# A change to a kernel

A Trainium2 kernel in raw Bass. Each change is traced through the code before it is run; then its result is given, and at the end why.

## The inputs

From the reference program:

~~~python
D_MODEL = 2048
BATCH = 1
SEQ = 512
DEPTH = 2
DEC_BATCH = 8
DEC_SEQ = 4
PAST_LEN = 2048
PAGE_SIZE = 128
N_HEADS = 8
HEAD_DIM = 128
N_KV_HEADS = 2
ATT_W = N_HEADS * HEAD_DIM
KV_W = N_KV_HEADS * HEAD_DIM
N_IDX_HEADS = 16
IDX_DIM = 64
TOPK_MAX = 256
CONV_W = D_MODEL // 2
CONV_K = 31
ROPE_THETA = 500000.0
QBLOCK = 128
EPS = 1e-6
IN_WIDTHS = (ATT_W, KV_W, KV_W, N_IDX_HEADS * IDX_DIM, IDX_DIM, N_IDX_HEADS, ATT_W, 2 * CONV_W, CONV_W, 2 * D_MODEL)
N_IN = sum(IN_WIDTHS)
kernel_name = 'dsa_conformer_gated_hybrid_step'
F32 = jnp.float32
_drawn_inputs = setup_inputs
def setup_inputs(seed: int = 0) -> dict:
    key = jax.random.key(seed)
    ks = jax.random.split(key, 24)
    n_pages = PAST_LEN // PAGE_SIZE
    n_phys = (DEC_BATCH * n_pages * 5) // 4
    nrm = jax.random.normal
    page_table = jax.random.permutation(ks[8], n_phys)[:DEC_BATCH * n_pages].reshape(DEC_BATCH, n_pages).astype(jnp.int32)
    return {
        'x_prompt': nrm(ks[0], (BATCH, SEQ, D_MODEL), F32),
        'x_sample': nrm(ks[1], (DEC_BATCH, DEC_SEQ, D_MODEL), F32),
        'c_prompt': nrm(ks[2], (BATCH, D_MODEL), F32),
        'c_sample': nrm(ks[3], (DEC_BATCH, D_MODEL), F32),
        'cache_k': nrm(ks[4], (DEPTH, n_phys, PAGE_SIZE, N_KV_HEADS, HEAD_DIM), F32),
        'cache_v': nrm(ks[5], (DEPTH, n_phys, PAGE_SIZE, N_KV_HEADS, HEAD_DIM), F32),
        'cache_kidx': nrm(ks[6], (DEPTH, n_phys, PAGE_SIZE, IDX_DIM), F32),
        'state_conv': 0.5 * nrm(ks[7], (DEPTH, DEC_BATCH, CONV_K - 1, CONV_W), F32),
        'page_table': page_table,
        'norm_g': 1.0 + 0.02 * nrm(ks[9], (DEPTH, D_MODEL), F32),
        'w_ada': 0.5 * D_MODEL ** -0.5 * nrm(ks[10], (DEPTH, D_MODEL, 3 * D_MODEL), F32),
        'b_ada': 0.01 * nrm(ks[11], (DEPTH, 3 * D_MODEL), F32),
        'w_in': D_MODEL ** -0.5 * nrm(ks[12], (DEPTH, D_MODEL, N_IN), F32),
        'q_norm_g': 1.0 + 0.02 * nrm(ks[13], (DEPTH, HEAD_DIM), F32),
        'k_norm_g': 1.0 + 0.02 * nrm(ks[14], (DEPTH, HEAD_DIM), F32),
        'idx_k_norm_g': 1.0 + 0.02 * nrm(ks[15], (DEPTH, IDX_DIM), F32),
        'conv_w': CONV_K ** -0.5 * nrm(ks[16], (DEPTH, CONV_K, CONV_W), F32),
        'conv_b': 0.01 * nrm(ks[17], (DEPTH, CONV_W), F32),
        'conv_ln_g': 1.0 + 0.02 * nrm(ks[18], (DEPTH, CONV_W), F32),
        'conv_ln_b': 0.01 * nrm(ks[19], (DEPTH, CONV_W), F32),
        'w_attn_out': ATT_W ** -0.5 * nrm(ks[20], (DEPTH, ATT_W, D_MODEL), F32),
        'w_conv_out': CONV_W ** -0.5 * nrm(ks[21], (DEPTH, CONV_W, D_MODEL), F32),
        'w_out': D_MODEL ** -0.5 * nrm(ks[22], (DEPTH, D_MODEL, D_MODEL), F32),
    }
def setup_inputs(seed=0):
    import zlib
    import numpy as np
    out = dict(_drawn_inputs(seed))
    spreads = {}
    factors = {'cache_k': 4.664,
     'cache_v': 3.641,
     'cache_kidx': 3.973,
     'norm_g': 2.694,
     'b_ada': 3.951,
     'q_norm_g': 8.0,
     'k_norm_g': 2.905,
     'idx_k_norm_g': 2.765,
     'conv_b': 8.0,
     'conv_ln_g': 8.0,
     'conv_ln_b': 8.0}
    for name, (base, spread) in spreads.items():
        noise = np.random.default_rng([zlib.crc32(name.encode()), seed]).standard_normal(out[name].shape)
        drawn = base * np.exp(spread * noise) if base else spread * noise
        out[name] = __import__('jax').numpy.asarray(drawn.astype(out[name].dtype))
    for name, factor in factors.items():
        out[name] = (out[name] * factor).astype(out[name].dtype)
    return out
~~~

## The kernel

This version passes the check below. Parts that the changes do not touch are left out, as marked.

~~~python
from contextlib import ExitStack
import concourse.bass as bass
from concourse import mybir
F32 = mybir.dt.float32
F32R = mybir.dt.float32r
I32 = mybir.dt.int32
ACT = mybir.ActivationFunctionType
ALU = mybir.AluOpType
AX_X = mybir.AxisListType.X
ds = bass.ds
P = 128
DEPTH, DM, SEQ, SEQS, STEPS = 2, 2048, 512, 8, 4
NS = SEQS * STEPS
TOK = SEQ + NS
# ... lines 15 to 19 left out
HEADS, HD, KVH, IH, ID = 8, 128, 2, 16, 64
GROUP = HEADS // KVH
ATT, KVW, CW_, TAPS = HEADS * HD, KVH * HD, DM // 2, 31
HIST = TAPS - 1
# ... lines 24 to 29 left out
CT_ = CW_ // P
# ... lines 31 to 43 left out
R_NORM, R_BADA, R_QG, R_KG, R_IG, R_CB, R_LG, R_LB, N_PAR = 0, 16, 64, 65, 66, 67, 75, 83, 91
# ... lines 45 to 72 left out
        half = dim // 8
# ... lines 74 to 93 left out
    for par in range(2):
# ... lines 95 to 102 left out
def need(e, sem, value):
    if value > 0:
        e.wait_ge(sem, value)
# ... lines 106 to 124 left out
ADA_FIRST = 64
ADA_ALL = 192
ADA_IN_MG = 28
def ada_slot(d):
    if d < ADA_FIRST:
        return (d + 6) % 7
    x = d - ADA_FIRST
    return 4 + x % 3 if x < ADA_IN_MG else 4 + (x - ADA_IN_MG) % 8
def ada_sem(d):
    return ada_slot(d) % 8
def ada_landed_at(d):
    return 16 * sum(1 for x in range(d + 1) if ada_sem(x) == ada_sem(d))
# ... lines 137 to 144 stand in the diff
def ada_turns(n, i, half):
    p = 4 * (n - N_MG - 1) + i
    return [d // 4 for d in range(ada_by(p - 1), ada_by(p)) if d % 4 == 3] if p >= 1 and half == 1 else []
def ada_loads(n, i):
    p = 4 * (n - N_MG - 1) + i
    def begun(d):
        use = next(x for x in range(61) if d < ada_by(x + 1))
        return max(use - 2, 0, ADA_IN_MG if ada_slot(d) >= 7 else 0)
    return [d for d in range(ADA_FIRST, ADA_ALL) if begun(d) == p]
# ... lines 154 to 193 left out
def trunk_kernel(nc, x_prompt, x_sample, c_prompt, c_sample, cache_k, cache_v, cache_kidx, state_conv, page_table,
# ... lines 195 to 198 left out
    with ExitStack() as ctx:
# ... lines 200 to 205 left out
        bias_spill = nc.dram_tensor("bias_spill", [NS, NKEY], F32).ap()
        def at(word, name, shape, dt=F32):
            assert word % 8 == 0
            with ExitStack() as area:
                if word:
                    area.enter_context(nc.sbuf_tensor(f"gap_{name}", [P, word], F32))
                return area.enter_context(nc.sbuf_tensor(name, shape, dt))
# ... lines 213 to 220 left out
        par = at(27536, "par", [P, DEPTH, N_PAR])
        cw = at(27720, "cw", [P, DEPTH, CT_, TAPS])
# ... lines 223 to 230 left out
        C = 28904
# ... lines 232 to 245 left out
        conv = at(C + 16512, "conv", [P, CT_ + 1, TOK])
        us = at(C + 21408, "us", [P, 2, SEQS, HIST + STEPS])
        d_odd = at(C + 21952, "d_odd", [P, TOK])
        state_rows = at(C + 22496, "state_rows", [120, 2, 2, P])
# ... lines 250 to 256 stand in the diff
        ln_sq = at(C + 21408, "ln_sq", [P, 2, TOK])
        bias_p = at(C + 23008, "bias_p", [P, NPR])
# ... lines 259 to 307 left out
        x_rows = at(C, "x_rows", [P, 5, DM])
        c_rows = at(C + 10240, "c_rows", [9, DM])
        par_rows = at(C + 12288, "par_rows", [N_PAR, DEPTH, P])
        conv_rows = at(C + 12544, "conv_rows", [TAPS, DEPTH, CW_])
        acc = ctx.enter_context(nc.psum_tensor("acc", [P, 4, 512], F32))
        aux = ctx.enter_context(nc.psum_tensor("aux", [P, 4, 512], F32))
# ... lines 314 to 317 left out
        def samp(ap):
            return ap.rearrange("p (b t) -> p b t", t=STEPS)
# ... lines 320 to 324 left out
        names = """w_landed0 w_landed1 w_landed2 w_landed3 w_hi w_lo w_used m0_done acc0_free acc1_free
            tables_in params_in rows_in cs_in x_turned x_copied c_turned c_zeroed c_ready params_turned params_ready eps_set
            sq_ready ssq_added ssq_ps rstd_x hs_ready hs_hi h_lo h_mid h_hi x_kept0 x_kept1 x_kept2 x_kept3
            ada_landed0 ada_landed1 ada_landed2 ada_landed3 ada_landed4 ada_landed5 ada_landed6
            ada_landed7 ada_used ada_rowed mod_turned mod_done
# ... lines 330 to 336 stand in the diff
            v_landed0 v_landed1 v_landed2 v_landed3 pv_s o_done peaks_ps peaks_done part_exp part_done part_ps w_done attn_ps ao_s
            ag_done split_hi split_lo gcv_in gat_in merged m_hi_done m_lo_done x_old_in0 x_old_in1 x_new_done
            kx_staged kv_staged y_turned y_copied ys_copied y_stored0 y_stored1 dve""".split()
        sems = {n: ctx.enter_context(nc.semaphore(n)) for n in names}
        S = type("Sems", (), sems)
# ... lines 342 to 350 left out
        class Steps:
            def __init__(self, e, s):
                self.e, self.s, self.n = e, s, 0
            def then(self, ins):
                ins.then_inc(self.s, 1)
                self.n += 1
            def wait(self, back=0):
                need(self.e, self.s, self.n - back)
        @block.sync
        def _(sp):
# ... lines 361 to 409 left out
            def load_kx(l, b):
                if b < 2:
                    sp.wait_ge(S.diag_done, l + 1)
                    sp.wait_ge(S.dots_ready, 32 * l + 32)
                    sp.wait_ge(S.kx_staged, 16 * DEPTH * SEQS * PAGES)
# ... lines 415 to 420 left out
            def load_k(l, q):
# ... lines 422 to 425 left out
                if b == 0:
                    sp.wait_ge(S.yc_stored, 64 * (l + 1))
# ... lines 428 to 438 left out
            def load_bias(l, b):
# ... lines 440 to 443 left out
                for j in range(4):
                    n = 516 if j == 3 else 512
                    src = bias_spill[4 * b:4 * b + 4, 512 * j:512 * j + n].unsqueeze(0).to_broadcast([HEADS, STEPS, n])
# ... lines 447 to 483 left out
            def window(l, h):
# ... lines 485 to 517 left out
                if h == at_ - at_ % 2:
                    sp.wait_ge(S.yc_stored, 64 * (l + 1))
                    sp.wait_ge(S.sraw_done, 8 * l + 8)
                    for half in range(2):
                        sp.dma_start(yc[:, 4 * half:4 * half + 4, :], yc_spill[:, 4 * half:4 * half + 4, :]).then_inc(S.yc_back, 16)
# ... lines 523 to 531 left out
            def aside(l, n, i):
# ... lines 533 to 545 left out
                if n == 1 and i == 0:
                    sp.dma_start(cv_sample[l, :, 0:HIST - STEPS, :], state_conv[l, :, STEPS:HIST, :]).then_inc(S.state_copied, 16)
# ... lines 548 to 552 left out
                if i < 2:
# ... lines 554 to 556 left out
                    if N_GC <= g < N_MB and i == 1:
                        c = g - N_GC
                        sp.wait_ge(S.gc_done, 8 * l + 2 * c + 2)
                        sp.dma_start(yc_spill[:, 2 * c:2 * c + 2, :], conv[:, 2 * c:2 * c + 2, :]).then_inc(S.yc_stored, 16)
# ... lines 561 to 579 left out
                    store_x(c - 1)
                if 1 <= c < 8 and i == 3 and l == 1:
                    store_y(c - 1)
# ... lines 583 to 589 stand in the diff
                for r0, n, src in ((R_NORM, 16, norm_g), (R_BADA, 48, b_ada), (R_QG, 1, q_norm_g), (R_KG, 1, k_norm_g),
                                   (R_CB, 8, conv_b), (R_LG, 8, conv_ln_g), (R_LB, 8, conv_ln_b)):
# ... lines 592 to 600 stand in the diff
                if m < 4:
                    sp.wait_ge(S.ada_used, max(d for d in range(ADA_FIRST) if ada_slot(d) == m) + 1)
                elif m < CHUNKS:
# ... lines 604 to 612 left out
            sp.wait_ge(S.tok_stored, 96 * DEPTH)
            sp.wait_ge(S.state_copied, 16 * DEPTH)
            for s in range(2):
                sp.wait_ge(u_stored[s], 128 * DEPTH)
                sp.wait_ge(y_stored[s], 128)
                sp.wait_ge(x_old_in[s], 64 * DEPTH)
# ... lines 619 to 626 left out
        def _(act):
# ... lines 628 to 641 left out
            def evict(l, n, m):
# ... lines 643 to 664 left out
                elif n < N_MG:
                    done(l, n, m)
                    place = (2 * (n - N_MA) + m) % 4
                    if N_GC <= n < N_MB:
                        if n < N_GC + 2:
                            act.wait_ge(gate_stored[place], 128 * l + 64)
                        else:
                            act.wait_ge(S.gc_done, 8 * l + 2 * (n - N_GC) + m - 3)
# ... lines 673 to 679 left out
                    else:
# ... lines 681 to 684 left out
                        elif 16 <= tile < 20:
                            act.wait_ge(S.gc_done, 8 * l + 8)
# ... lines 687 to 700 left out
            def row_copy(e):
                act.wait_ge(S.ada_used, 4 * e + 4)
                need(act, S.mod_turned, e - 1)
                act.activation(rows[:, e % 2, :], aux[:, e % 2, 0:256], ACT.Copy).then_inc(S.ada_rowed, 1)
# ... lines 705 to 717 left out
            def window(l, h):
# ... lines 719 to 746 left out
                if s == 2:
                    act.wait_ge(S.mean_ps, l + 1)
                    act.activation(pair(ln_mean[:, :]), aux[:, 0:2, 0:HALF], ACT.Copy, scale=1.0 / CW_).then_inc(S.mean_done, 1)
                if 3 <= s < 7:
                    for c in (2 * s - 6, 2 * s - 5):
                        act.wait_ge(S.cent_done, 8 * l + c + 1)
                        if c >= 2:
                            act.wait_ge(S.cvar_in, 8 * l + c - 1)
                        act.activation(ln_sq[:, c % 2, :], conv[:, c, :], ACT.Square).then_inc(S.csq_done, 1)
                if s == 8:
                    act.wait_ge(S.var_ps, l + 1)
                    act.activation(pair(ln_rstd[:, :]), aux[:, 0:2, 0:HALF], ACT.Sqrt, scale=1.0 / CW_, bias=eps[:, :]).then_inc(S.cstd_done, 1)
                if 9 <= s < 13:
                    for c in (2 * s - 18, 2 * s - 17):
                        act.wait_ge(S.ln_done, 8 * l + c + 1)
                        act.activation(conv[:, c, :], conv[:, c, :], ACT.Silu, scale=par[:, l, R_LG + c:R_LG + c + 1],
                                       bias=par[:, l, R_LB + c:R_LB + c + 1]).then_inc(S.silu_done, 1)
# ... lines 764 to 809 left out
            def split(l, k):
                if k < 8:
                    act.wait_ge(S.yc_back, 32 * l + 32)
# ... lines 813 to 825 left out
            def aside(l, n, i, half):
# ... lines 827 to 839 left out
                    for k in range(8, 16):
                        split(l, k)
                if l == 0 and n > N_MG:
# ... lines 843 to 850 stand in the diff
            act.wait_ge(S.c_zeroed, 1)
            act.activation(c_pad[:, :, 0:9], aux[:, 1, 0:144].rearrange("p (k n) -> p k n", n=9), ACT.Silu).then_inc(S.c_ready, 1)
            for e in range(ADA_FIRST // 4):
                row_copy(e)
                if 1 <= e <= KT // 2:
                    for k in (2 * e - 2, 2 * e - 1):
                        act.wait_ge(S.x_turned, k + 1)
                        act.activation(x_v[:, k, 0:SEQ], acc[:, 2 * (k % 2), :], ACT.Copy).then_inc(S.x_copied, 1)
                        act.activation(x_v[:, k, SEQ:TOK], acc[:, 2 * (k % 2) + 1, 0:NS], ACT.Copy).then_inc(S.x_copied, 1)
# ... lines 860 to 865 left out
            for l in range(DEPTH):
# ... lines 867 to 881 left out
        def _(pe):
# ... lines 883 to 929 left out
            def turn_rows(e):
                pe.wait_ge(S.ada_rowed, e + 1)
                need(pe, S.mod_done, e)
                for a in range(2):
                    last = pe.matmul(aux[:, 2, 18 * (e % 2) + 9 * a:18 * (e % 2) + 9 * a + 9], rows[:, e % 2, P * a:P * a + P],
                                     con[:, T_COMB:T_COMB + 9], start=True, stop=True)
                last.then_inc(S.mod_turned, 1)
            def tile_extras(l, g, m):
# ... lines 938 to 940 left out
                if g == N_KI and l == 1:
                    pe.wait_ge(S.mod_done, ADA_ALL // 4)
# ... lines 943 to 956 left out
            def turn_tok(l):
# ... lines 958 to 969 left out
                pe.matmul(aux[:, 3, 320:320 + NS], con[0:IH, T_EXP:T_EXP + P], wi_new[:, SEQ:TOK], start=True, stop=True).then_inc(S.tok_turned, 1)
# ... lines 971 to 989 left out
            def turn_u(l, c):
                pe.wait_ge(S.u_done, 8 * l + c + 1)
                need(pe, S.u_copied, 8 * l + c)
                pe.wait_ge(S.state_taken, 8 * l + c + 1)
                pe.transpose(aux[0:HIST, 3, 256:256 + P], conv[:, c + 1, SEQ:SEQ + HIST], ident)
                pe.transpose(aux[0:NS, 3, 256 + P:512], u_s[:, c % 2, :], ident).then_inc(S.u_turned, 1)
            def turn_kx(l, b):
                pe.wait_ge(kx_landed[b % 2], 64 * (4 * l + b // 2 + 1))
                need(pe, S.kx_copied, 8 * l + b)
# ... lines 999 to 1002 left out
                        last = pe.transpose(aux[:, f, P * kk:P * kk + P], kx[:, b % 2, f, kk].rearrange("p a d -> p (a d)"), ident)
                last.then_inc(S.kx_turned, 1)
            def dots_s(l, b, f):
# ... lines 1006 to 1011 stand in the diff
                if b == 0 and f == 0:
                    pe.wait_ge(S.u_copied, 8 * l + 8)
                    pe.wait_ge(S.state_taken, 8 * l + 8)
# ... lines 1015 to 1018 left out
            def dots_tail(l):
                pe.wait_ge(S.srelu_done, 17 * l + 16)
                for b in range(SEQS):
                    last = pe.matmul(aux[0:64, 2, STEPS * b:STEPS * b + STEPS], qi_blk[0:64, b, 0:64],
                                     ki_new[0:64, SEQ + STEPS * b:SEQ + STEPS * b + STEPS], start=True, stop=True)
# ... lines 1024 to 1030 left out
            def logits_p(l, w):
                qt, g, hp = P_UNITS[w]
                n = P * (qt + 1)
                if w == 0:
                    pe.wait_ge(S.cstd_done, l + 1)
# ... lines 1036 to 1105 left out
            def window(l, h):
# ... lines 1107 to 1127 left out
                if h == H_SUM + 2:
                    pe.wait_ge(S.mean_in, l + 1)
                    fp32_pair(0, ones, ln_sum[:, :]).then_inc(S.mean_ps, 1)
                if h == H_SUM + 8:
                    pe.wait_ge(S.cvar_in, 8 * l + 8)
                    fp32_pair(0, ones, ln_sum[:, :]).then_inc(S.var_ps, 1)
# ... lines 1134 to 1168 left out
            def turn_y(l, c):
                pe.wait_ge(S.x_new_done, 16 * l + 2 * c + 2)
                need(pe, S.y_copied, c)
                need(pe, S.ys_copied, c)
                for a in range(2):
                    for t in range(4):
                        pe.transpose(aux[:, a, P * t:P * t + P], x_v[:, 2 * c + a, P * t:P * t + P], ident)
                    last = pe.transpose(aux[0:NS, 2, P * a:P * a + P], x_v[:, 2 * c + a, SEQ:TOK], ident)
                last.then_inc(S.y_turned, 1)
            def aside(l, n, i, half):
# ... lines 1179 to 1181 left out
                    window(l, 8 * (n - N_GLU) + 2 * i + half)
                if l == 0 and n > N_MG:
                    for d in ada_range(n, i, half):
# ... lines 1185 to 1195 stand in the diff
            pe.wait_ge(S.c_ready, 1)
            for e in range(ADA_FIRST // 4):
# ... lines 1198 to 1204 stand in the diff
                            c0 = TAPS * (CT_ * l + j)
# ... lines 1206 to 1212 stand in the diff
                    for k in (2 * e - 2, 2 * e - 1):
                        need(pe, S.x_copied, 2 * (k - 1))
                        for t, (t0, n) in enumerate(TT):
                            out = acc[:, 2 * (k % 2), t0:t0 + n] if t < 4 else acc[:, 2 * (k % 2) + 1, 0:n]
                            last = pe.transpose(out, x_rows[0:n, t, k * P:(k + 1) * P], ident[0:n, 0:n])
                        last.then_inc(S.x_turned, 1)
                if e == 10:
                    sum_squares(0)
            turn_rows(ADA_FIRST // 4 - 1)
# ... lines 1222 to 1227 stand in the diff
                    for i in range(4):
                        for m in range(2):
                            half_chunk(l, n, i, m)
                            aside(l, n, i, m)
            turn_y(DEPTH - 1, 7)
        @block.vector
        def _(dve):
            st = Steps(dve, S.dve)
            def bc(ap, n):
                return ap.unsqueeze(2).to_broadcast([ap.shape[0], ap.shape[1], n])
            def mod_columns(e):
                l, g = divmod(e, 24)
                dve.wait_ge(S.mod_turned, e + 1)
                dve.tensor_tensor(mod[:, l, 2 * g:2 * g + 2, :], aux[:, 2, 18 * (e % 2):18 * (e % 2) + 18].rearrange("p (a n) -> p a n", n=9),
                                  bc(par[:, l, R_BADA + 2 * g:R_BADA + 2 * g + 2], 9), ALU.add).then_inc(S.mod_done, 1)
            def sum_square(l, k):
# ... lines 1244 to 1246 left out
                else:
                    dve.wait_ge(S.ssq_added, 16 * l + k)
                    dve.tensor_tensor(ssq[:, :], ssq[:, :], sq[:, :], ALU.add).then_inc(S.ssq_added, 1)
# ... lines 1250 to 1253 left out
            def input_norm(l):
                dve.wait_ge(S.rstd_x, l + 1)
                st.then(dve.reciprocal(rstd[:, :], rstd[:, :]))
                st.wait()
# ... lines 1258 to 1262 left out
            def layer_input(l):
                st.wait()
                def steps(ap):
                    return ap.unsqueeze(3).to_broadcast([P, KT, SEQS, STEPS])
                t1, t0 = (hs_t[:, a].rearrange("p k (b t) -> p k b t", t=STEPS) for a in (1, 0))
                st.then(dve.tensor_tensor(t1, t1, steps(mod[:, l, 16:32, 1:9]), ALU.mult))
                st.wait()
                dve.tensor_tensor(t0, t1, steps(mod[:, l, 0:16, 1:9]), ALU.add).then_inc(S.hs_ready, 1)
                def mid(k):
                    if k >= 4:
                        dve.wait_ge(S.h_lo, h_made(l, k - 4))
                    dve.scalar_tensor_tensor(out=h_t[:, k % 4, :], in0=x_v[:, k, 0:SEQ], scalar=mod[:, l, 16 + k, 0:1], in1=rstd[:, 0:SEQ],
                                             op0=ALU.mult, op1=ALU.mult).then_inc(S.h_mid, 1)
# ... lines 1276 to 1278 left out
                if l == 1:
                    dve.wait_ge(S.ada_used, ADA_ALL)
                for k in range(KT):
# ... lines 1282 to 1288 left out
                    dve.scalar_tensor_tensor(out=act_lo[:, k, 0:SEQ], in0=h_t[:, k % 4, :], scalar=mod[:, l, k, 0:1],
                                             in1=act_hi[:, k, 0:SEQ].bitcast(F32), op0=ALU.add, op1=ALU.subtract).then_inc(S.h_lo, 1)
            def rope(l, g, m):
# ... lines 1292 to 1305 left out
                dve.tensor_tensor(pair(swapped), aux[:, 2:4, 0:HALF], pair(cs[:, sin, :]), ALU.mult).then_inc(S.swap_used, 1)
                st.then(dve.tensor_tensor(x, x, cs[:, cos, :], ALU.mult))
                st.wait()
                dve.wait_ge(S.swap_used, 21 * l + r + 1)
                if g == N_KI or g >= N_K:
# ... lines 1311 to 1314 left out
                    st.wait()
                    dve.tensor_tensor(out, swapped, std, ALU.mult).then_inc(S.rope_done, 1)
                else:
                    dve.tensor_tensor(out, swapped, x, ALU.add).then_inc(S.rope_done, 1)
# ... lines 1319 to 1329 left out
            def score(l, u):
# ... lines 1331 to 1342 left out
                st.wait()
                dve.scalar_tensor_tensor(out=s, in0=relu_p[:, 1, 0:n], scalar=w[1], in1=s, op0=ALU.mult, op1=ALU.add).then_inc(S.score_done, 1)
# ... lines 1345 to 1348 left out
            def make_u(l, c):
# ... lines 1350 to 1354 left out
                sig, u = gate[:, s, :], conv[:, c + 1, :]
                st.then(dve.tensor_tensor(u[:, HIST:HIST + HALF], acc[:, 2, 0:HALF], sig[:, 0:HALF], ALU.mult))
                st.then(dve.tensor_tensor(u[:, HIST + HALF:HIST + SEQ], acc[:, 3, 0:SEQ - HALF], sig[:, HALF:SEQ], ALU.mult))
                dve.tensor_tensor(u_s[:, s, :], acc[:, 3, SEQ - HALF:HALF], sig[:, SEQ:TOK], ALU.mult).then_inc(S.acc1_free, 1)
                st.then(dve.memset(u[:, 0:HIST], 0.0))
                st.wait()
                dve.wait_ge(S.acc1_free, a + 1)
# ... lines 1362 to 1379 stand in the diff
                dve.tensor_copy(us[:, c % 2, :, 0:HIST], aux[:, 3, 0:240].rearrange("p (b k) -> p b k", b=SEQS)).then_inc(S.state_taken, 1)
            def tap(l, t):
                c, k = divmod(t, TAPS)
                d = conv[:, c, 0:SEQ]
                out = d if k % 2 == 0 else d_odd[:, 0:SEQ]
                src, w = conv[:, c + 1, k:k + SEQ], cw[:, l, c, k:k + 1]
                if k == 0:
                    st.wait()
                    if c >= 1:
                        dve.wait_ge(S.u_turned, 8 * l + c)
                    st.then(dve.tensor_scalar(out, src, w, par[:, l, R_CB + c:R_CB + c + 1], ALU.mult, ALU.add))
                elif k == 1:
                    st.then(dve.tensor_scalar(out, src, w, None, ALU.mult))
                else:
                    st.wait(back=1)
                    st.then(dve.scalar_tensor_tensor(out=out, in0=src, scalar=w, in1=out, op0=ALU.mult, op1=ALU.add))
                if k == TAPS - 1:
                    st.wait()
                    st.then(dve.tensor_tensor(d, d, d_odd[:, 0:SEQ], ALU.add))
            def turn_qi(l):
                dve.wait_ge(S.tok_stored, 96 * (l + 1))
                st.then(dve.memset(qi_blk[:, :, :], 0.0))
                st.wait()
                dve.wait_ge(S.rope_done, 21 * l + 21)
                for p in range(2):
                    for h in range(2):
                        src = qi[64 * h:64 * h + 64, :, SEQ:TOK].rearrange("p j (b t) -> p b j t", t=STEPS)
# ... lines 1407 to 1409 left out
            def as_bias(work, scores):
                st.then(dve.tensor_tensor(scores, work, scores, ALU.is_equal))
                st.wait()
                return dve.tensor_scalar(scores, scores, -BIG, None, ALU.mult)
            def top_p(l, x):
                qt, r = 1 + x // 16, x % 16
                sl = slice(QOFF[qt], QOFF[qt] + P * (qt + 1))
                src = bias_p[:, sl] if r == 0 else work_p[:, sl]
                st.wait()
                st.then(dve.max(top8[:, :], src))
                st.wait()
                st.then(dve.match_replace(work_p[:, sl], top8[:, :], src, NEG))
                if r == 15:
                    st.wait()
# ... lines 1424 to 1426 left out
            def top_s(l, x):
                src = sc_s[:, :] if x < 2 else work_s[:, :]
# ... lines 1429 to 1431 left out
                st.wait()
# ... lines 1433 to 1436 left out
                if x == 63:
                    st.wait()
                    as_bias(work_s[:, :], sc_s[:, :]).then_inc(S.bias_done, 1)
            def softmax_p(l, w):
# ... lines 1441 to 1445 left out
                st.wait()
# ... lines 1447 to 1449 left out
                st.wait()
                dve.tensor_scalar(npeak_p[:, s, :], peak_p[:, s, :], -1.0, None, ALU.mult).then_inc(S.praw_done, 1)
# ... lines 1452 to 1460 left out
            def turn_q(l):
                dve.wait_ge(S.yc_stored, 64 * (l + 1))
# ... lines 1463 to 1466 left out
                st.wait()
                for g in range(KVH):
                    src = q_att[:, GROUP * g:GROUP * g + GROUP, SEQ:TOK].rearrange("p j (b t) -> p b j t", t=STEPS)
# ... lines 1470 to 1478 left out
            def softmax_s(l, b):
# ... lines 1480 to 1484 left out
                st.wait()
                dve.tensor_scalar(npeak_s[:, b:b + 1], peak_s[:, b:b + 1], -1.0, None, ALU.mult).then_inc(S.sraw_done, 1)
            def tail_s(l, b):
                st.then(dve.memset(p_tail[:, :], 0.0))
                st.wait()
                dve.wait_ge(S.exp_s, 8 * l + b + 1)
                dve.tensor_copy(p_tail[:, STEPS * b:STEPS * b + STEPS], probs_s[:, 512:516]).then_inc(S.ps_ready, 1)
# ... lines 1492 to 1494 left out
            def peaks(l):
# ... lines 1496 to 1498 left out
                for j in range(1, 4):
                    st.wait()
                    st.then(dve.tensor_tensor(peak_t[:, :], peak_t[:, :], x[:, NS * j:NS * j + NS], ALU.max))
                st.wait()
                dve.tensor_tensor(part_t[:, :].rearrange("b (j r) -> b j r", j=4), x.rearrange("b (j r) -> b j r", j=4),
                                  peak_t[:, :].unsqueeze(1).to_broadcast([SEQS, 4, NS]), ALU.subtract).then_inc(S.peaks_done, 1)
            def parts(l):
                dve.wait_ge(S.part_exp, l + 1)
                st.then(dve.tensor_tensor(part_z[:, :], part_t[:, :], aux[0:SEQS, 2, P:2 * P], ALU.mult))
                st.wait()
                st.then(dve.tensor_tensor(z_t[:, :], part_z[:, 0:NS], part_z[:, NS:2 * NS], ALU.add))
                for j in range(2, 4):
                    st.wait()
                    st.then(dve.tensor_tensor(z_t[:, :], z_t[:, :], part_z[:, NS * j:NS * j + NS], ALU.add))
                st.wait()
                st.then(dve.reciprocal(z_t[:, :], z_t[:, :]))
                st.wait()
                dve.tensor_tensor(part_z[:, :].rearrange("b (j r) -> b j r", j=4), part_t[:, :].rearrange("b (j r) -> b j r", j=4),
                                  z_t[:, :].unsqueeze(1).to_broadcast([SEQS, 4, NS]), ALU.mult).then_inc(S.part_done, 1)
            def weights(l):
                dve.wait_ge(S.part_ps, l + 1)
                dve.tensor_tensor(w_rows[:, :, :], con[:, T_ROWS:T_ROWS + NS].unsqueeze(1).to_broadcast([P, SEQS, NS]),
                                  bc(aux[:, 2, 256:256 + SEQS], NS), ALU.mult).then_inc(S.w_done, 1)
            def keep_s(l):
                dve.wait_ge(S.attn_ps, l + 1)
                for b in range(SEQS):
                    ins = dve.tensor_copy(q_att[:, :, SEQ + STEPS * b:SEQ + STEPS * b + STEPS],
                                          aux[:, 3, NS * b:NS * b + NS].rearrange("p (h t) -> p h t", t=STEPS))
                ins.then_inc(S.ao_s, 1)
# ... lines 1528 to 1534 stand in the diff
                        dve.wait_ge(u_stored[a], 128 * (l + 1))
                    st.then(dve.tensor_tensor(ln_sum[:, :], conv[:, 0, :], conv[:, 1, :], ALU.add))
                    for c in range(2, CT_):
                        st.wait()
                        ins = dve.tensor_tensor(ln_sum[:, :], ln_sum[:, :], conv[:, c, :], ALU.add)
                        st.then(ins) if c < CT_ - 1 else ins.then_inc(S.mean_in, 1)
                if 3 <= s < 7:
                    if s == 3:
                        dve.wait_ge(S.mean_done, l + 1)
                    for c in (2 * s - 6, 2 * s - 5):
                        dve.tensor_tensor(conv[:, c, :], conv[:, c, :], ln_mean[:, :], ALU.subtract).then_inc(S.cent_done, 1)
                if 4 <= s < 8:
                    for c in (2 * s - 8, 2 * s - 7):
                        dve.wait_ge(S.csq_done, 8 * l + c + 1)
                        if c == 0:
                            dve.tensor_copy(ln_sum[:, :], ln_sq[:, 0, :]).then_inc(S.cvar_in, 1)
                        else:
                            dve.wait_ge(S.cvar_in, 8 * l + c)
                            dve.tensor_tensor(ln_sum[:, :], ln_sum[:, :], ln_sq[:, c % 2, :], ALU.add).then_inc(S.cvar_in, 1)
                if s == 9:
                    dve.wait_ge(S.cstd_done, l + 1)
                    dve.wait_ge(S.cent_done, 8 * l + 8)
                    st.then(dve.reciprocal(ln_rstd[:, :], ln_rstd[:, :]))
                    st.wait()
                if 9 <= s < 13:
                    for c in (2 * s - 18, 2 * s - 17):
                        dve.tensor_tensor(conv[:, c, :], conv[:, c, :], ln_rstd[:, :], ALU.mult).then_inc(S.ln_done, 1)
            def window(l, h):
# ... lines 1563 to 1573 left out
                if h == H_KTAIL + 2:
                    dve.wait_ge(S.mixed, 17 * l + 17)
                    st.then(dve.tensor_copy(sc4[:, :], aux[:, 3, :]))
                    dve.tensor_tensor(sc_s[:, PAST:NKEY], aux[0:NS, 2, 256:256 + STEPS], con[0:NS, T_UMS:T_UMS + STEPS], ALU.min).then_inc(S.sc_ready, 1)
# ... lines 1578 to 1611 left out
            def gated_conv(l, n, m):
                t = 2 * (n - N_GC) + m
                dve.wait_ge(acc_free[m], acc_set(l, n) + 1)
                dve.wait_ge(S.silu_done, 8 * l + t + 1)
                dve.tensor_tensor(conv[:, t, :], conv[:, t, :], gate[:, t % 4, :], ALU.mult).then_inc(S.gc_done, 1)
            def gated_attn(l, n, m):
# ... lines 1618 to 1622 left out
                dve.tensor_copy(ga_s[:, t, :], gate[:, t % 4, SEQ:TOK]).then_inc(S.ga_used, 1)
            def rest_of(l, k):
                dve.wait_ge(S.split_hi, 16 * l + k + 1)
                src = yc[:, k, :] if k < 8 else q_att[:, k - 8, :]
                dve.tensor_tensor(act_lo[:, k, :], src, act_hi[:, k, :].bitcast(F32), ALU.subtract).then_inc(S.split_lo, 1)
            def merge_conv(l, c, m):
# ... lines 1629 to 1636 left out
                dve.tensor_tensor(pair(tmp[:, m, :]), accv(m), pair(gates[:, m, :]), ALU.mult).then_inc(acc_free[m], 1)
            def merge_attn(l, c, m):
# ... lines 1639 to 1644 left out
                dve.tensor_tensor(pair(gates[:, 2 + m, :]), accv(m), pair(gates[:, 2 + m, :]), ALU.mult).then_inc(acc_free[m], 1)
                dve.wait_ge(acc_free[m], acc_set(l, n, 1) + 1)
                dve.tensor_tensor(tmp[:, m, :], tmp[:, m, :], gates[:, 2 + m, :], ALU.add).then_inc(S.merged, 1)
# ... lines 1648 to 1651 left out
            def new_x(l, c, m):
                n, k = N_OUT + c, 2 * c + m
                old, g = x_old[:, 2 * (c % 2) + m, :], mod[:, l, 32 + k, :]
                if m == 0:
                    dve.wait_ge(x_old_in[c % 2], 16 * (4 * l + c // 2 + 1))
                    dve.wait_ge(S.m0_done, acc_set(l, n) + 1)
                    if c == 0:
                        dve.wait_ge(S.mod_done, ADA_ALL // 4 if l else 24)
# ... lines 1660 to 1663 left out
                dve.tensor_tensor(samp(xs_t[:, :]), samp(acc[:, 2 * m + 1, HALF - NS:HALF]), bc(g[:, 1:9], STEPS), ALU.mult).then_inc(acc_free[m], 1)
                dve.wait_ge(acc_free[m], acc_set(l, n) + 1)
                st.wait()
                dve.tensor_tensor(x_v[:, k, SEQ:TOK], xs_t[:, :], old[:, SEQ:TOK], ALU.add).then_inc(S.x_new_done, 1)
# ... lines 1668 to 1672 left out
            def aside(l, n, i, half):
# ... lines 1674 to 1684 left out
                if n == N_MG and i == 0 and half == 1:
                    dve.wait_ge(S.ao_s, l + 1)
                    dve.wait_ge(S.ga_used, 8 * l + 8)
                    dve.tensor_tensor(q_att[:, :, SEQ:TOK], q_att[:, :, SEQ:TOK], ga_s[:, :, :], ALU.mult).then_inc(S.ag_done, 1)
# ... lines 1689 to 1698 left out
                if c == 7 and i == 3 and half == 1 and l < DEPTH - 1:
# ... lines 1700 to 1702 left out
                if 1 <= c and i == 0 and l < DEPTH - 1:
                    sum_square(l + 1, 2 * c - 2 + half)
                if l == DEPTH - 1 and c >= 1 and i == 1 and half == 0:
                    keep_y(c - 1)
# ... lines 1707 to 1713 stand in the diff
            dve.wait_ge(S.params_turned, 1)
            st.then(dve.tensor_copy(par[:, :, :].rearrange("p l n -> p (l n)"), aux[:, 2, 0:DEPTH * N_PAR]))
            dve.tensor_copy(cw[:, :, :, :].rearrange("p l j k -> p (l j k)"), aux[:, 3, 0:DEPTH * CT_ * TAPS]).then_inc(S.params_ready, 1)
            st.wait()
            for e in range(ADA_FIRST // 4):
                if e >= 1:
                    mod_columns(e - 1)
# ... lines 1721 to 1725 left out
            mod_columns(ADA_FIRST // 4 - 1)
            input_scale(0)
            for l in range(DEPTH):
                layer_input(l)
                for n in range(NG):
                    for i in range(4):
                        for half in range(2):
                            aside(l, n, i, half)
# ... lines 1734 to 1739 stand in the diff
        'norm_g', 'w_ada', 'b_ada', 'w_in', 'q_norm_g', 'k_norm_g', 'idx_k_norm_g', 'conv_w', 'conv_b', 'conv_ln_g',
        'conv_ln_b', 'w_attn_out', 'w_conv_out', 'w_out']
_OUTS = [(1, SEQ, DM), (SEQS, STEPS, DM), (DEPTH, 1, SEQ, KVH, HD), (DEPTH, 1, SEQ, KVH, HD), (DEPTH, 1, SEQ, ID),
         (DEPTH, 1, HIST, CW_), (DEPTH, SEQS, STEPS, KVH, HD), (DEPTH, SEQS, STEPS, KVH, HD), (DEPTH, SEQS, STEPS, ID),
         (DEPTH, SEQS, HIST, CW_)]
# ... lines 1745 to 1763 left out
~~~

## The check

Each version is built for the chip and then run in the instruction-level simulator with its race detector on. The run must end, and the outputs must be finite and agree with the reference within bounds. A version can fail by a data race, a semaphore race, a deadlock, NaN or inf, wrong values, a read of memory that it has not written, or a refusal by the build. The simulator fills memory that was never written with NaN and refuses most reads of bytes that still belong to an earlier tile.

## Change 1, to the kernel above

~~~diff
--- before.py
+++ after.py
@@ -137,8 +137,8 @@
 def ada_before(d):
     return max([x + 1 for x in range(d) if ada_slot(x) == ada_slot(d)], default=0)
 def ada_by(p):
-    return ADA_ALL if p > 60 else ADA_FIRST + (p if p <= ADA_IN_MG else ADA_IN_MG + 3 * (p - ADA_IN_MG))
-ADA_TAIL = range(ADA_ALL - 4, ADA_ALL)
+    return ADA_ALL if p > 60 else ADA_FIRST + (p if p <= ADA_IN_MG else ADA_IN_MG + 23 * (p - ADA_IN_MG) // 8)
+ADA_TAIL = range(ADA_ALL - 8, ADA_ALL)
 def ada_range(n, i, half):
     p = 4 * (n - N_MG - 1) + i
     return range(ada_by(p), ada_by(p + 1)) if p >= 0 and half == 1 else range(0)
@@ -250,7 +250,6 @@
         u_tok = at(C + 8896, "u_tok", [NS, 2, 2, P])
         u_s = at(C + 15968, "u_s", [P, 2, NS])
         d_s = at(C + 16032, "d_s", [P, CT_, NS])
-        d_s_odd = at(C + 16288, "d_s_odd", [P, NS])
         ln_sum = at(C + 8896, "ln_sum", [P, TOK])
         ln_mean = at(C + 9952, "ln_mean", [P, TOK])
         ln_rstd = at(C + 10496, "ln_rstd", [P, TOK])
@@ -330,7 +329,7 @@
             aux_ready swap_used std_ready rope_done tok_turned tok_done tok_stored
             dots_ready relu_done score_done diag_done kx_landed0 kx_landed1 kx_turned kx_copied sdots_ready srelu_done mixed sc_ready sc_moved
             state_in0 state_in1 state_used state_taken u_done u_turned u_copied u_stored0 u_stored1 state_copied
-            mean_in mean_ps mean_done cent_done csq_done cvar_in var_ps cstd_done ln_done silu_done gc_done yc_stored yc_back
+            conv_s_done mean_in mean_ps mean_done cent_done csq_done cvar_in var_ps cstd_done ln_done silu_done gc_done yc_stored yc_back
             gate_stored0 gate_stored1 gate_stored2 gate_stored3 ga_used
             bias_done bias_stored logits_p praw_done exp_p rsum_done p_ready ptr_p ptc_p pv_p ao_p
             k_landed0 k_landed1 k_landed2 k_turned k_cp_a k_cp_b qblk_done logits_s brep_in0 brep_in1 sraw_done exp_s ps_ready pts_ps pts_done
@@ -583,7 +582,8 @@
             sp.dma_start(con[:, :], table[:, 0:N_CON]).then_inc(S.tables_in, 16)
             sp.dma_start(pages[:, :], page_table.rearrange("(a b) n -> a (b n)", a=1)).then_inc(S.tables_in, 16)
             sp.dma_start(c_rows[0:1, :], c_prompt).then_inc(S.tables_in, 16)
-            sp.dma_start(c_rows[1:9, :], c_sample).then_inc(S.tables_in, 16)
+            for a in range(0, DM, DM // 2):
+                sp.dma_start(c_rows[1:9, a:a + DM // 2], c_sample[:, a:a + DM // 2]).then_inc(S.tables_in, 16)
             for d in range(7):
                 load_ada(d)
             for l in range(DEPTH):
@@ -592,9 +592,12 @@
                     sp.dma_start(par_rows[r0:r0 + n, l, :], src[l].rearrange("(r p) -> r p", p=P)).then_inc(S.params_in, 16)
                 for a in range(2):
                     sp.dma_start(par_rows[R_IG:R_IG + 1, l, 64 * a:64 * a + 64], idx_k_norm_g[l].rearrange("(r p) -> r p", r=1)).then_inc(S.params_in, 16)
-                sp.dma_start(conv_rows[:, l, :], conv_w[l]).then_inc(S.params_in, 16)
+                for a in range(0, CW_, CW_ // 2):
+                    sp.dma_start(conv_rows[0:HIST, l, a:a + CW_ // 2], conv_w[l, 0:HIST, a:a + CW_ // 2]).then_inc(S.params_in, 16)
+                sp.dma_start(conv_rows[HIST:TAPS, l, :], conv_w[l, HIST:TAPS, :]).then_inc(S.params_in, 16)
             sp.dma_start(x_rows[:, 0:4, :], x_prompt[0].rearrange("(t p) n -> p t n", p=P)).then_inc(S.rows_in, 16)
-            sp.dma_start(x_rows[0:NS, 4, :], x_sample.rearrange("b t n -> (b t) n")).then_inc(S.rows_in, 16)
+            for a in range(0, DM, DM // 2):
+                sp.dma_start(x_rows[0:NS, 4, a:a + DM // 2], x_sample.rearrange("b t n -> (b t) n")[:, a:a + DM // 2]).then_inc(S.rows_in, 16)
             for d in range(7, ADA_FIRST):
                 load_ada(d)
             for m in range(CHUNKS + 4):
@@ -843,8 +846,8 @@
                     for d in ada_range(n, i, half):
                         if d % 4 == 3:
                             row_copy(d // 4)
-                if l == 1 and n == 0 and i == 1 and half == 0:
-                    row_copy(ADA_ALL // 4 - 1)
+                if l == 1 and n == 0 and i == 1:
+                    row_copy(ADA_ALL // 4 - 2 + half)
                 if l == DEPTH - 1 and n > N_OUT and i == 1 and half == 0:
                     y_copy(n - N_OUT - 1)
             act.wait_ge(S.c_turned, 1)
@@ -1006,6 +1009,8 @@
                 pe.wait_ge(S.kx_copied, 8 * l + b + 1)
                 pe.wait_ge(S.diag_done, l + 1)
                 need(pe, S.srelu_done, 17 * l + 2 * b + f)
+                if b == 0 and f == 0:
+                    pe.wait_ge(S.conv_s_done, 8 * l + 8)
                 pe.matmul(aux[:, 2, :], qi_blk[:, b, :], kx_t[:, f, :], start=True, stop=True).then_inc(S.sdots_ready, 1)
             def mix_s(l, b, f):
                 pe.wait_ge(S.srelu_done, 17 * l + 2 * b + f + 1)
@@ -1185,11 +1190,11 @@
                         ada(d)
                     for e in ada_turns(n, i, half):
                         turn_rows(e)
-                if l == 1 and n == 0 and i == 2:
+                if l == 1 and n == 0 and i == 3:
                     turn_rows(ADA_ALL // 4 - 2 + half)
                 if l == DEPTH - 1 and n > N_OUT and i == 1 and half == 0:
                     turn_y(l, n - N_OUT - 1)
-            pe.wait_ge(S.tables_in, 64)
+            pe.wait_ge(S.tables_in, 80)
             for k in range(KT):
                 last = pe.transpose(aux[:, 1, 9 * k:9 * k + 9], c_rows[:, k * P:(k + 1) * P], ident[0:9, 0:9])
             last.then_inc(S.c_turned, 1)
@@ -1198,7 +1203,7 @@
                 for i in range(4):
                     ada(4 * e + i)
                 if e == 1:
-                    pe.wait_ge(S.params_in, 160 * DEPTH)
+                    pe.wait_ge(S.params_in, 192 * DEPTH)
                     for l in range(DEPTH):
                         pe.transpose(aux[:, 2, N_PAR * l:N_PAR * l + N_PAR], par_rows[:, l, :], ident[0:N_PAR, 0:N_PAR])
                         for j in range(CT_):
@@ -1206,7 +1211,7 @@
                             last = pe.transpose(aux[:, 3, c0:c0 + TAPS], conv_rows[:, l, j * P:(j + 1) * P], ident[0:TAPS, 0:TAPS])
                     last.then_inc(S.params_turned, 1)
                     pe.wait_ge(S.params_ready, 1)
-                    pe.wait_ge(S.rows_in, 32)
+                    pe.wait_ge(S.rows_in, 48)
                 if e >= 1:
                     turn_rows(e - 1)
                 if 1 <= e <= KT // 2:
@@ -1222,6 +1227,7 @@
             for l in range(DEPTH):
                 if l >= 1:
                     sum_squares(l)
+                    turn_rows(ADA_ALL // 4 - 3)
                     for d in ADA_TAIL:
                         ada(d)
                 for n in range(NG):
@@ -1362,18 +1368,16 @@
                 dve.wait_ge(S.state_taken, 8 * l + c + 1)
                 dve.tensor_copy(us[:, s, :, HIST:HIST + STEPS], samp(u_s[:, s, :])).then_inc(S.u_done, 1)
                 dve.wait_ge(S.u_done, 8 * l + c + 1)
-                for k in range(TAPS):
-                    out = samp(d_s[:, c, :] if k % 2 == 0 else d_s_odd[:, :])
-                    src, w = us[:, s, :, k:k + STEPS], cw[:, l, c, k:k + 1]
-                    if k == 0:
-                        st.then(dve.tensor_scalar(out, src, w, par[:, l, R_CB + c:R_CB + c + 1], ALU.mult, ALU.add))
-                    elif k == 1:
-                        st.then(dve.tensor_scalar(out, src, w, None, ALU.mult))
-                    else:
-                        st.wait(back=1)
-                        st.then(dve.scalar_tensor_tensor(out=out, in0=src, scalar=w, in1=out, op0=ALU.mult, op1=ALU.add))
-                st.wait()
-                st.then(dve.tensor_tensor(d_s[:, c, :], d_s[:, c, :], d_s_odd[:, :], ALU.add))
+                products = aux[:, 2, 0:2 * SEQS * TAPS].rearrange("p (b t k) -> p b t k", b=SEQS, k=TAPS)
+                need(dve, S.conv_s_done, 8 * l + c)
+                for t0 in range(0, STEPS, 2):
+                    st.wait()
+                    for t in range(2):
+                        st.then(dve.tensor_tensor(products[:, :, t, :], us[:, s, :, t0 + t:t0 + t + TAPS],
+                                                  cw[:, l, c, :].unsqueeze(1).to_broadcast([P, SEQS, TAPS]), ALU.mult))
+                    st.wait()
+                    ins = dve.tensor_reduce(samp(d_s[:, c, :])[:, :, t0:t0 + 2], products, AX_X, ALU.add)
+                    st.then(ins) if t0 == 0 else ins.then_inc(S.conv_s_done, 1)
             def take_state(l, c):
                 dve.wait_ge(S.state_used, 8 * l + c + 1)
                 st.wait()
@@ -1528,7 +1532,8 @@
             def normalise(l, s):
                 if s == 0:
                     st.wait()
-                    st.then(dve.tensor_copy(conv[:, 0:CT_, SEQ:TOK], d_s[:, :, :]))
+                    dve.wait_ge(S.conv_s_done, 8 * l + 8)
+                    st.then(dve.tensor_tensor(conv[:, 0:CT_, SEQ:TOK], d_s[:, :, :], bc(par[:, l, R_CB:R_CB + CT_], NS), ALU.add))
                     st.wait()
                     dve.wait_ge(S.sc_moved, 64 * (l + 1))
                     for a in range(2):
@@ -1707,7 +1712,7 @@
                 if l == 0 and n > N_MG:
                     for e in ada_turns(n, i, half):
                         mod_columns(e)
-                if l == 1 and n == 0 and i == 2:
+                if l == 1 and n == 0 and i == 3:
                     mod_columns(ADA_ALL // 4 - 2 + half)
             dve.memset(eps[:, :], EPS).then_inc(S.eps_set, 1)
             dve.memset(c_pad[:, :, :], 0.0).then_inc(S.c_zeroed, 1)
@@ -1734,6 +1739,7 @@
                 if l < DEPTH - 1:
                     input_scale(l + 1)
                     sum_square(l + 1, 15)
+                    mod_columns(ADA_ALL // 4 - 3)
                     input_norm(l + 1)
             keep_y(7)
 _INS = ['x_prompt', 'x_sample', 'c_prompt', 'c_sample', 'cache_k', 'cache_v', 'cache_kidx', 'state_conv', 'page_table',
~~~

### Trace

1. The hunks, in order.
 - `ada_by`/`ADA_TAIL`: the late rate goes from 3 to 23/8 per step; the tail grows from 4 to 8 tiles.
 - `d_s_odd` is removed. Semaphore `conv_s_done` is added.
 - `c_sample` becomes two DMAs, `conv_w` three per layer, and `x_sample` two. The totals become 80, `192 * DEPTH` and 48.
 - ACT: `row_copy(46 + half)` at l=1, n=0, i=1.
 - PE: `dots_s` waits for `conv_s_done`; `turn_rows(46 + half)` moves to i=3; `turn_rows(45)` is added before the tail.
 - DVE: `make_u` uses products in `aux` bank 2 and a reduce. `normalise` adds the bias. `mod_columns(45)` is added, and 46 and 47 move to i=3.

2. DMA counts. `tables_in` has con, pages, c_prompt and two halves: 5 × 16 = 80. `params_in` has 7 + 2 + 2 + 1 = 12 per layer, so 192. `rows_in` has 1 + 2 = 3, so 48. Rows 0:30 and 30:31 cover all 31 taps, and the column halves cover 1024 and 2048. The printed waits match. Other waits on these three names, if any, lie in left-out lines.

3. Schedule of `ada`. ada_by(57) = 92 + 83 = 175, ada_by(58) = 92 + 86 = 178, ada_by(59) = 92 + 89 = 181, ada_by(60) = 92 + 92 = 184. Step p=59 runs 181 to 183 and the tail runs 184 to 191, so every tile appears once.
 Turns: p=59 turns range(178, 181), whose d=179 gives e=44. d=183 (e=45) would be turned at p=60, which is past the last step. The added `turn_rows(ADA_ALL // 4 - 3)` is e=45, followed by 46 and 47. The sequence is complete on PE and on DVE (`mod_columns` 44, 45, 46, 47).

4. Row copies. d=183 is in p=59's range, so ACT does `row_copy(45)` there. It waits for `ada_used` 184 and `mod_turned` 44, and turn 43 (d=175, used at p=57) is issued at p=58. `row_copy(46)` needs `mod_turned` 45 and `row_copy(47)` needs 46, supplied by turn 45 before the tail. Each has its supplier earlier, so there is no cycle.
 The eight tail tiles fill rows 46 and 47. By `row_copy` these sit in `aux` banks 0 and 1, last holding rows 44 and 45. Row 45 is known copied because `turn_rows(45)` waits for `ada_rowed` 46 before the tail on the same queue. Both banks are therefore free.

5. Can SP block on the tail loads? Tiles 184 to 191 have use=60, so they begin at p=58. Tile 191 reuses the slot of 183, which is used at p=59, one step later than the step that issues the load. The passing schedule already has this shape: d=92 (x=28, slot 4) has use 28 and begins at 26, while d=91 (x=27, slot 4 + 27 % 3 = 4) is used at p=27. SP thus already survives waiting one step ahead. The loop `for m in range(CHUNKS + 4)` agrees with weight chunks being loaded ahead of the asides. Elsewhere two steps consume at most 6 tiles, below the 8 slots, so other late reuses wait for no later step.

6. `turn_rows(45)` directly after `sum_squares(1)` writes `aux` bank 2, columns 18 to 35. Could it overwrite a sum that ACT has not read? The body of `sum_squares` is left out. The prologue issues `sum_squares(0)` at e=10, then `ada(44..47)` and `turn_rows(10)` into bank 2 columns 0 to 17, with no printed wait between for the root. A sum lying in those columns would already be destroyed there. The DVE order `sum_square(l + 1, 15)`, `mod_columns(45)`, `input_norm` supplies the last square before it waits for the turn, so no circular wait appears. `layer_input(1)` waits for `ada_used` 192, and the tail needs nothing from it.

7. Moving the last turns to i=3. Row copies come at i=1 and turns 46 and 47 at i=3 halves 0 and 1, on PE and DVE alike. `tile_extras` waits for `mod_done` 48 at `N_KI` in layer 1. If that call preceded i=3 half 1 of n=0 on PE, PE would block itself. A tile's extras need its finished accumulation over i = 0..3, so they naturally come later. The call itself is left out.

8. New sample convolution. Per pair, products hold 8 × 2 × 31 = 496 fp32, inside one 512-word bank. `us` is read at t0+t .. t0+t+30; the last trip is 3..33, within 34 columns. Each value multiplies `cw[:, l, c, k]`, and the reduce over the innermost 31 gives [P, 8, 2] into `d_s` columns t0, t0+1 of each sequence. This is the old sum without its bias. `bc(par[:, l, R_CB:R_CB + CT_], NS)` restores the bias once, in shape [P, 8, 32].
 The multiply has two SBUF inputs starting at partition 0 and writes PSUM in fp32; the reduce has one PSUM input. The Trainium skill's page PSUM — Partial Sum Buffer allows fp32 VectorE writes and one PSUM input.

9. Ordering inside DVE. The skill's page VectorE: DVE Perf Modes says the drain does not make same-engine read-after-write safe, so waits are needed. The `us` copies are covered by `u_done`. Both products go through `st.then`, and `st.wait()` precedes the reduce. The t0=0 reduce goes through `st`, and the next trip opens with `st.wait()`. The t0=2 reduce increments `conv_s_done`, and the next c waits for 8l + c before overwriting products. For c=3, l=1 that is 11: 8 from layer 0 plus 3.
 Reuse of a `us` slot: both reads are counted by `st` and waited for before the reduce. `normalise` waits for 8l + 8 before reading `d_s`. Only DVE increments this semaphore, in order.

10. Bank 2 against other engines. The PSUM page says that two engines in one bank and quadrant collide, whatever the columns. Later users: `dots_s(0, 0)` now waits for `conv_s_done` 8l + 8, and `dots_tail` and the attention uses follow it. `turn_u` and `take_state` use bank 3, which is a different bank.
 Earlier users: rope's swapped pair in `aux[:, 2:4]`, consumed by DVE itself. A last rope issued after `make_u(0)` would race. The call order is left out; the GLU windows follow the rope tiles, and `turn_qi` takes `rope_done` 21 for index work that runs in them. The printed line of `turn_tok` uses bank 3, while its other lines are left out. Layer 0's ada turns happen only in the prologue and past `N_MG`, and layer 1's are consumed by `mod_done` 48.

11. Does the new `dots_s` wait deadlock? It needs `make_u(7)`, hence the end of the last GLU chunk. The neighbouring wait in `mix_s` already demands `state_taken` 8l + 8 and `u_copied` 8l + 8, and the latter also needs that chunk and `turn_u(7)`. `dots_s(0, 0)` precedes that wait by little, and `make_u(7)` needs no later PE work that is printed. A block would require `dots_s(0, 0)` to be queued before the last GLU chunk; no printed line shows that.

12. Weighing. No printed line yields a failure. The riskiest access is the DVE product write into bank 2. It is closed towards the following PE write by `pe.wait_ge(S.conv_s_done, 8 * l + 8)`, while the preceding rope and token turns rest on unprinted call order. Second is the tail-load wait, closed by the same one-step lookahead at d=92. The forecast is a pass, with a bank-2 race as the main residual risk.

Verdict before the run: it passes the check (chance of passing: 75 in 100).

### Result

The version passed the check. It also gave the right result on a Trainium2 chip.

## Why change 1 passed

A near version deadlocked:

~~~text
DeadlockException: Deadlock detected!
simulate(): machine quiescent with 48 timeline(s) still parked — deadlock:
  core 0 I-11910: parked on SemWait { wait: SyncWait { sync_type: semaphore, id: 145, ant_name: Some("mod_turned"), wait_mode: sem_ge_imm, wait_value: Some(46), wait_reg: None }, receive_overhead_ns: 8 }
  core 0 I-28326: parked on SemWait { wait: SyncWait { sync_type: semaphore, id: 128, ant_name: Some("h_lo"), wait_mode: sem_ge_imm, wait_value: Some(39), wait_reg: None }, receive_overhead_ns: 29 }
[cut]
~~~

From that version to this one:

~~~diff
--- before.py
+++ after.py
@@ -1228,4 +1228,5 @@
                 if l >= 1:
                     sum_squares(l)
+                    turn_rows(ADA_ALL // 4 - 3)
                     for d in ADA_TAIL:
                         ada(d)
@@ -1739,4 +1740,5 @@
                     input_scale(l + 1)
                     sum_square(l + 1, 15)
+                    mod_columns(ADA_ALL // 4 - 3)
                     input_norm(l + 1)
             keep_y(7)
~~~

The change is most easily broken at the join between the spread-out `ada` tiles and the longer tail. `ada_by(60)` is 184 and the last step, p=59, turns only `range(178, 181)`. That holds d=179, row 44. Tile 183 completes row 45, whose turn would fall at p=60, which does not exist. `turn_rows(ADA_ALL // 4 - 3)` before `ADA_TAIL` supplies it, and `mod_columns(ADA_ALL // 4 - 3)` consumes it.

The near version lacks both lines, so `mod_turned` stands at 45 after turns 0 to 44. ACT's `row_copy(47)` in n=0, i=1 executes `need(act, S.mod_turned, e - 1)`, a wait for 46. That is the printed value, so I-11910 is likely this wait. The next turn, `turn_rows(46)`, comes only at i=3. Another timeline waits for `h_lo` 39. Likely ACT, once parked, no longer makes the rounded inputs that `h_lo` depends on, so PE never reaches `turn_rows(46)` at i=3; those ACT lines are not printed. Even at i=3, `turn_rows(46)` would wait for `mod_done` 46, which stays at 45 without `mod_columns(45)`.

The rule comes from the code: `row_copy(e)` needs e - 1 turns, and each must be issued without needing that copy. With the two lines, 46 is reached before the tail. The simulator run passed, and a separate chip run gave the right result.

The trace in hindsight. Steps 3 and 4 decided it: row 45 has no step left, and `row_copy(47)` needs 46, "supplied by turn 45 before the tail". That is the wait value in the near version's message.

Step 5 is false in "other late reuses wait for no later step". Tiles 189 and 190 reuse the slots of 181 and 182, which are also used at p=59, while their loads begin at p=58; 191 is not alone. The schedule still ran.

Steps 6, 7, 10 and 11 rested partly on left-out bodies or call order. The simulator pass settles for this build the bank-2 race, the `tile_extras` wait and the new `dots_s` wait. Step 12 ranked bank 2 above the turn chain; no run shows a fault there.

To carry over. When a pipelined schedule's rate or tail length changes, recount which item's follow-up falls past the last step, and check that each wait's count is supplied before the work that would otherwise supply it is blocked.
